# A change to a kernel

A Trainium2 kernel in Tile. Each change is traced through the code before it is run; then its result is given, and at the end why.

## The inputs

From the reference program:

~~~python
D_MODEL = 1024
BATCH = 1
SEQ = 512
DEPTH = 2
HEAD_DIM = 64
CHUNK = 64
FOX_HEADS = 4
FOX_BLOCK = 128
GLA_HEADS = 4
GLA_LOWRANK = 16
GLA_TAU = 16.0
RET_HEADS = 4
ROPE_THETA = 10000.0
SSD_HEADS = 8
SSD_GROUPS = 2
SSD_STATE = 64
SSD_CONV = 4
SSD_INNER = SSD_HEADS * HEAD_DIM
SSD_CONV_CH = SSD_INNER + 2 * SSD_GROUPS * SSD_STATE
FOX_W = FOX_HEADS * HEAD_DIM
GLA_W = GLA_HEADS * HEAD_DIM
RET_W = RET_HEADS * HEAD_DIM
N_BRANCH = 4
FFN_HIDDEN = ((8 * D_MODEL + 3 * 256 - 1) // (3 * 256)) * 256
NORM_EPS = 1e-6
IN_SPLITS = (FOX_W, FOX_W, FOX_W, FOX_HEADS,
             GLA_W, GLA_W, GLA_W, GLA_LOWRANK, GLA_W,
             RET_W, RET_W, RET_W, RET_W,
             SSD_INNER, SSD_CONV_CH, SSD_HEADS,
             N_BRANCH * D_MODEL)
N_IN = sum(IN_SPLITS)
kernel_name = 'hybrid_fox_gla_ret_ssd_trunk'
~~~

The reference program's inputs, by name, type and shape:

~~~text
x: float32 [1, 512, 1024]
positions: int32 [1, 512]
ln1: float32 [2, 1024]
ln2: float32 [2, 1024]
w_in: float32 [2, 1024, 8220]
fox_bf: float32 [2, 4]
fox_qn: float32 [2, 64]
fox_kn: float32 [2, 64]
gla_w2: float32 [2, 16, 256]
gla_b: float32 [2, 256]
gla_norm: float32 [2, 64]
ret_norm: float32 [2, 64]
ssd_conv_w: float32 [2, 4, 768]
ssd_conv_b: float32 [2, 768]
ssd_dt_bias: float32 [2, 8]
ssd_a_log: float32 [2, 8]
ssd_d: float32 [2, 8]
ssd_norm: float32 [2, 512]
w_up_a: float32 [2, 256, 1024]
w_up_b: float32 [2, 256, 1024]
w_up_c: float32 [2, 256, 1024]
w_up_d: float32 [2, 512, 1024]
w_out: float32 [2, 1024, 1024]
w_ffn_in: float32 [2, 1024, 5632]
w_ffn_out: float32 [2, 2816, 1024]
~~~

## The kernel

This version passes the check below. Parts that the changes do not touch are left out, as marked.

~~~python
import math
from contextlib import ExitStack
import numpy as np
import concourse.bass as bass
import concourse.tile as tile
from concourse import mybir
from concourse._compat import with_exitstack
F32 = mybir.dt.float32
F32R = mybir.dt.float32r
I32 = mybir.dt.int32
AF = mybir.ActivationFunctionType
ALU = mybir.AluOpType
AX = mybir.AxisListType
PSUM = bass.MemoryType.PSUM
P = 128
S = 512
D = 1024
KD = D // P
NB = S // P
FFN = 2816
NF = FFN // P
DEPTH = 2
NH = 4
EPS = 1e-6
BIG = -3.0e38
C_FQ, C_FK, C_FV, C_FF = 0, 256, 512, 768
C_GQ, C_GK, C_GV, C_GLR, C_GR = 772, 1028, 1284, 1540, 1556
C_RQ, C_RK, C_RV, C_RG = 1812, 2068, 2324, 2580
C_Z, C_X, C_DT, C_G = 2836, 3348, 4116, 4124
SLAB = 8
AHEAD = 2
WARM = 11
TILE = 5.2
PACE = (5.0, 5.0, 5.0, 8.0)
WIDE = 256 + 28
BLOCKS = 26 * 8 + 24 + 2 * 16 + 32 * 8 + 80 + 64 + 2 * NF * 8 + NF * 8
SLABS = DEPTH * BLOCKS // SLAB
LOGG = np.log(1.0 - 2.0 ** (-5.0 - np.arange(NH, dtype=np.float64)))
def _const_parts():
    i = np.arange(P)
    same = (i[:, None] // 64) == (i[None, :] // 64)
    up = (i[:, None] <= i[None, :]).astype(np.float64)
    perm = np.zeros((P, P))
    for m in range(P):
        if m % 64 < 32:
            perm[m + 32, m] = -1.0
        else:
            perm[m - 32, m] = 1.0
    dret = np.zeros((P, NH, P))
    rel = i[None, :] - i[:, None]
    for h in range(NH):
        dret[:, h, :] = np.where(rel >= 0, np.exp(np.maximum(rel, 0) * LOGG[h]), 0.0) * 0.125
    qdec = np.zeros((P, 2, P))
    for j in range(2):
        for half in range(2):
            qdec[64 * half:64 * half + 64, j, :] = np.exp((i + 1.0) * LOGG[2 * j + half])[None, :]
    kdec = np.exp((P - 1.0 - i)[:, None] * LOGG[None, :]) * 0.125
    inv = (10000.0 ** (-np.arange(32) / 32.0))[i % 32][:, None]
    sgn = np.repeat(np.array([-1.0] * 4 + [1.0] * 8)[None, :], P, 0)
    one = np.ones((P, 1))
    exact = [
        ("uo", np.concatenate([up] + [np.ones((P, P))] * 3, 1)),
        ("lst", (i[:, None] > i[None, :]).astype(np.float64)),
        ("bones", same.astype(np.float64)),
        ("ubd", up * same),
        ("perm", perm),
    ]
    return exact, [
        ("ident", np.eye(P)),
        ("dret", dret.reshape(P, -1)),
        ("qdec", qdec.reshape(P, -1)),
        ("kdec", kdec),
        ("inv", inv),
        ("sgn", sgn),
        ("eps", one * EPS),
        ("one", one),
        ("hpi", one * (math.pi / 2)),
    ]
def _layout(parts):
    off, at = {}, 0
    for n, w in parts:
        off[n] = (at, w)
        at += w
    return off, at
EXACT_OFF, EXACT_N = _layout([(n, a.shape[1]) for n, a in _const_parts()[0]])
CONST_OFF, CONST_N = _layout([(n, a.shape[1]) for n, a in _const_parts()[1]])
PAR_OFF, PAR_N = _layout([
    ("ln1", 8), ("ln2", 8), ("fqn", 1), ("fkn", 1), ("gn", 1), ("rn", 1), ("sn", 4),
    ("cw", 24), ("cb", 6), ("dsk", 4), ("b12", 12), ("alog", 8), ("w2", 256),
])
def _bits8(v):
    m, e = math.frexp(v)
    return math.ldexp(math.floor(m * 256) / 256, e)
def _two_pi_parts():
    r, out = 2 * math.pi, []
    for _ in range(3):
        c = _bits8(r)
        out.append(c)
        r -= c
    return out + [float(np.float32(r))]
@with_exitstack
def trunk(ctx: ExitStack, tc: tile.TileContext, keys, xin, pos, wst, par, ext, cst, out):
    nc = tc.nc
    V, A, G, T = nc.vector, nc.scalar, nc.gpsimd, nc.tensor
    cp = ctx.enter_context(tc.tile_pool(name="cp", bufs=1))
    wp = ctx.enter_context(tc.tile_pool(name="wp", bufs=3))
    bp = ctx.enter_context(tc.tile_pool(name="bp", bufs=1))
    gp = ctx.enter_context(tc.tile_pool(name="gp", bufs=2))
    vp = ctx.enter_context(tc.tile_pool(name="vp", bufs=2))
    tp = ctx.enter_context(tc.tile_pool(name="tp", bufs=34))
    sp = ctx.enter_context(tc.tile_pool(name="sp", bufs=3))
    pm = ctx.enter_context(tc.tile_pool(name="pm", bufs=4, space=PSUM))
    px = ctx.enter_context(tc.tile_pool(name="px", bufs=4, space=PSUM))
    uid = [0]
    def nm(s):
        uid[0] += 1
        return f"{s}{uid[0]}"
    def TT(dtype=F32):
        return tp.tile([P, S], dtype, tag="t", name=nm("t"))
    def MM():
        return pm.tile([P, S], F32, tag="mm", name=nm("mm"))
    def MX():
        return px.tile([P, S], F32, tag="mx", name=nm("mx"))
    def SM(shape, tag, bufs=None):
        return sp.tile(shape, F32, tag=tag, name=nm(tag), bufs=bufs)
    def chunked(ap, n=NB):
        return ap.rearrange("p (c t) -> p c t", c=n)
    def mm(o, l, r, start, stop):
        T.matmul(o, lhsT=l, rhs=r, start=start, stop=stop, skip_group_check=True)
    def mm3(o, l, r, start, stop):
        (lh, ll), (rh, rl) = l, r
        mm(o, lh, rh, start, False)
        mm(o, ll, rh, False, False)
        mm(o, lh, rl, False, stop)
    def mm2(o, l, r, start, stop):
        pairs = [(a, r) for a in l] if isinstance(l, tuple) else [(l, b) for b in r]
        for i, (a, b) in enumerate(pairs):
            mm(o, a, b, start and i == 0, stop and i == 1)
    def split(src, hi, lo):
        A.copy(out=hi, in_=src)
        V.tensor_tensor(out=lo, in0=src, in1=hi.bitcast(F32), op=ALU.subtract)
        return hi, lo
    def split_tile(t):
        return split(t, TT(F32R), TT(F32R))
    def split_small(t, shape, tag):
        return split(t, sp.tile(shape, F32R, tag=tag + "h", name=nm(tag), bufs=1), sp.tile(shape, F32R, tag=tag + "l", name=nm(tag), bufs=1))
    seen = {"set": None, "last": None}
    def order(a, b):
        tc.add_manual_dep(a.ins, b.ins.name, mybir.DependencyInfo(mybir.DependencyClass.NoSync, mybir.DependencyReason.DATA), reason="table")
    def act(out, in_, func, **kw):
        want = {AF.Ln: "natural_log_exp_and_others", AF.Exp: "natural_log_exp_and_others", AF.Silu: "silu_and_others", AF.Sin: "silu_and_others", AF.Sigmoid: "sigmoid_and_others"}.get(func)
        pre = None
        if want and want != seen["set"]:
            pre = A.preload_act_table_set(want)
            if seen["last"] is not None:
                order(pre, seen["last"])
            seen["set"] = want
            seen["pre"] = pre
        i = A.activation(out=out, in_=in_, func=func, **kw)
        if want:
            order(i, seen["pre"])
            seen["last"] = i
        return i
    raw, ready = [], []
    def load():
        n = len(raw)
        if n < SLABS:
            t = wp.tile([P, SLAB * P], F32, tag="wr", name=nm("wr"))
            for h in halves(n):
                nc.sync.dma_start(out=t[:, h], in_=wst[n][:, h])
            raw.append(t)
    def halves(n):
        w = SLAB * P
        return [slice(0, w // 2), slice(w // 2, w)] if n < 2 else [slice(0, w)]
    def convert():
        n = len(ready)
        if n < SLABS:
            hi = wp.tile([P, SLAB * P], F32R, tag="wh", name=nm("wh"))
            lo = wp.tile([P, SLAB * P], F32R, tag="wl", name=nm("wl"))
            for h in halves(n):
                split(raw[n][:, h], hi[:, h], lo[:, h])
            ready.append((hi, lo))
            raw[n] = None
    def ahead(n):
        while len(ready) < min(SLABS, n):
            if len(raw) == len(ready):
                load()
            convert()
    def block(*key, width=1):
        n = len(keys)
        if n % SLAB == 0:
            ahead(n // SLAB + AHEAD)
            if n // SLAB:
                ready[n // SLAB - 1] = None
        for i in range(width):
            keys.append(key[:-1] + (key[-1] + i * P,))
        i = n % SLAB
        hi, lo = ready[n // SLAB]
        sl = slice(i * P, (i + width) * P)
        return hi[:, sl], lo[:, sl]
    def wide(l, k):
        if k % 3 == 0:
            n = len(keys)
            assert n % SLAB == 0
            ahead(n // SLAB + AHEAD)
            keys.extend([("wide", l, k, 0)] * SLAB)
        hi, lo = ready[len(keys) // SLAB - 1]
        sl = slice((k % 3) * WIDE, (k % 3 + 1) * WIDE)
        return hi[:, sl], lo[:, sl]
    x = cp.tile([P, KD, S], F32, name="x")
    pr = cp.tile([P, DEPTH, PAR_N], F32, name="pr")
    nc.sync.dma_start(out=x[:, 0], in_=xin[:, 0])
    nc.scalar.dma_start(out=pr[:, 0], in_=par[:, 0])
    load()
    for a, b in ((1, 2), (2, 4)):
        nc.sync.dma_start(out=x[:, a:b], in_=xin[:, a:b])
    load()
    for a in (4, 6):
        nc.sync.dma_start(out=x[:, a:a + 2], in_=xin[:, a:a + 2])
    load()
    cs = cp.tile([P, CONST_N], F32, name="cs")
    cr = cp.tile([P, EXACT_N], F32R, name="cr")
    posi = cp.tile([P, S], I32, name="posi")
    def constants():
        for o in range(0, EXACT_N, S):
            t = TT()
            nc.scalar.dma_start(out=t, in_=ext[:, o:o + S])
            G.tensor_copy(out=cr[:, o:o + S], in_=t)
        nc.scalar.dma_start(out=cs, in_=cst)
        nc.scalar.dma_start(out=posi, in_=pos)
        nc.scalar.dma_start(out=pr[:, 1:], in_=par[:, 1:])
    warm = TT()
    G.memset(warm, 0.0)
    wps = MM()
    for _ in range(WARM):
        mm(wps[:, :P], warm[:, :P], warm[:, :P], True, True)
    def C(n):
        o, w = CONST_OFF[n]
        return cs[:, o:o + w]
    def R(n):
        o, w = EXACT_OFF[n]
        return cr[:, o:o + w]
    ident = C("ident")
    lst, bones, ubd, perm, uo = (R(n) for n in ("lst", "bones", "ubd", "perm", "uo"))
    U, ones = uo[:, :P], uo[:, P:2 * P]
    Uf = U.bitcast(F32)
    dret = C("dret").rearrange("p (h t) -> p h t", h=NH)
    qdec = C("qdec").rearrange("p (h t) -> p h t", h=2)
    kdec = C("kdec")
    eps, one, hpi = C("eps"), C("one"), C("hpi")
    sbd = cp.tile([P, 7, 2, P], F32, name="sbd")
    G.memset(sbd, 0.0)
    cosT = cp.tile([P, S], F32, name="cosT")
    sinT = cp.tile([P, S], F32, name="sinT")
    def rotary():
        ang = TT()
        V.tensor_copy(out=ang, in_=posi)
        V.tensor_scalar(out=ang, in0=ang, scalar1=C("inv"), scalar2=None, op0=ALU.mult)
        n = TT()
        V.tensor_scalar(out=n, in0=ang, scalar1=1.0 / (2 * math.pi), scalar2=12582912.0, op0=ALU.mult, op1=ALU.add)
        V.tensor_scalar(out=n, in0=n, scalar1=-12582912.0, scalar2=None, op0=ALU.add)
        for c in _two_pi_parts():
            V.scalar_tensor_tensor(out=ang, in0=n, scalar=-c, in1=ang, op0=ALU.mult, op1=ALU.add)
        V.tensor_scalar(out=ang, in0=ang, scalar1=3.1415925, scalar2=-3.1415925, op0=ALU.min, op1=ALU.max)
        act(out=sinT, in_=ang, func=AF.Sin)
        act(out=n, in_=ang, func=AF.Abs)
        act(out=cosT, in_=n, func=AF.Sin, scale=-1.0, bias=hpi)
    def newton(r, total, width, a=None):
        a = TT() if a is None else a
        V.scalar_tensor_tensor(out=a, in0=total, scalar=width * EPS, in1=r, op0=ALU.add, op1=ALU.mult)
        V.scalar_tensor_tensor(out=a, in0=a, scalar=-0.5 / width, in1=r, op0=ALU.mult, op1=ALU.mult)
        V.scalar_tensor_tensor(out=r, in0=a, scalar=1.5, in1=r, op0=ALU.add, op1=ALU.mult)
    def rstd_of(total, width):
        r = TT()
        act(out=r, in_=total, func=AF.Ln, scale=1.0 / width, bias=eps)
        act(out=r, in_=r, func=AF.Exp, scale=-0.5)
        newton(r, total, width)
        return r
    class Norm:
        def __init__(self, gain):
            self.gain = gain
            self.hi = bp.tile([P, KD, S], F32R, tag="xh", name=nm("xh"))
            self.lo = bp.tile([P, KD, S], F32R, tag="xl", name=nm("xl"))
            self.part = []
        def __getitem__(self, k):
            return self.hi[:, k], self.lo[:, k]
        def feed(self, k, squares=True):
            g = self.gain[:, k:k + 1]
            act(out=self.hi[:, k], in_=x[:, k], func=AF.Copy, scale=g)
            V.scalar_tensor_tensor(out=self.lo[:, k], in0=x[:, k], scalar=g, in1=self.hi[:, k].bitcast(F32), op0=ALU.mult, op1=ALU.subtract)
            if squares:
                self.square(k)
        def square(self, k):
            last = k == KD - 1
            sq = TT()
            act(out=sq, in_=x[:, k], func=AF.Square)
            if k < 2:
                self.part.append(sq)
            else:
                e = G if k % 2 else V
                e.tensor_tensor(out=self.part[k % 2], in0=self.part[k % 2], in1=sq, op=ALU.add)
            if last:
                V.tensor_tensor(out=self.part[0], in0=self.part[0], in1=self.part[1], op=ALU.add)
                self.sum = self.part[0]
        def rstd(self, tokens=False):
            ps = MM()
            mm2(ps, ones, split_tile(self.sum), True, True)
            if tokens:
                pt = MM()
# ... lines 310 to 317 left out
    def group(name, l, cols, src, nk, hook=None):
        ps = [MX() for _ in cols]
        for k in range(nk):
            if hook and k == 4:
                hook()
            for i, c in enumerate(cols):
                mm3(ps[i], block(name, l, k, c), src[k], k == 0, k == nk - 1)
        return ps
    def proj(name, l, c, src, nk):
        ps = MM()
        for k in range(nk):
            mm3(ps, block(name, l, k, c), src[k], k == 0, k == nk - 1)
        return ps
    def layer(l, n1):
        def PR(n):
            o, w = PAR_OFF[n]
            return pr[:, l, o:o + w]
        fill = []
        def pull(us):
            while us > 0 and fill:
                cost, f = fill.pop(0)
                f()
                us -= cost
        def drain(gen, us):
            for want in gen:
                pull(us * (1 if want is None else want))
        def mix(a, b):
            n = max(len(a), len(b))
            return [t for i in range(n) for l_ in (a, b) for t in l_[i:i + 1]]
# ... lines 347 to 349 left out
        def conv(i, src):
            c = TT()
            V.tensor_scalar(out=c, in0=src, scalar1=cw[:, 18 + i:19 + i], scalar2=cb[:, i:i + 1], op0=ALU.mult, op1=ALU.add)
            for d in (1, 2, 3):
                kk = 3 - d
                V.scalar_tensor_tensor(out=c[:, d:], in0=src[:, :S - d], scalar=cw[:, kk * 6 + i:kk * 6 + i + 1], in1=c[:, d:], op0=ALU.mult, op1=ALU.add)
            act(out=c, in_=c, func=AF.Silu)
            xs[i] = c
        def scaled(ps, scale=None):
            t = TT()
            if scale is None:
                V.tensor_tensor(out=t, in0=ps, in1=n1.r, op=ALU.mult)
            else:
                V.scalar_tensor_tensor(out=t, in0=ps, scalar=scale, in1=n1.r, op0=ALU.mult, op1=ALU.mult)
            return t
        def first():
            for k in range(KD):
                n1.square(k)
            constants()
# ... lines 369 to 379 left out
        def keep(dst, i, c, scale=None):
            def go():
                dst[i] = scaled(proj("w_in", l, c, n1, KD), scale)
            return TILE, go
        def tokmajor(dst, c):
            st = {}
            def go(half):
                def f():
                    if half == 0:
                        dst.append(vp.tile([P, NB, 256], F32, tag="v", name=nm("v")))
# ... lines 390 to 403 left out
        gv = [vp.tile([P, NB, 256], F32, tag="v", name=nm("v"))]
        glr = SM([P, NB, 16], "glr", 1)
        v12 = SM([P, NB, 12], "v12", 1)
        pw = [MX() for _ in range(NB)]
        for k in range(KD):
# ... lines 409 to 412 left out
        for tb in range(NB):
            rt = n1.rt[:, tb:tb + 1]
            V.scalar_tensor_tensor(out=v12[:, tb], in0=pw[tb][:, 256:268], scalar=rt, in1=PR("b12"), op0=ALU.mult, op1=ALU.add)
            V.tensor_scalar(out=glr[:, tb], in0=pw[tb][:, 268:284], scalar1=rt, scalar2=None, op0=ALU.mult)
            act(out=gv[0][:, tb], in_=pw[tb][:, :256], func=AF.Copy, scale=rt)
        sg = C("sgn").unsqueeze(1).broadcast_to([P, NB, 12])
        V.tensor_tensor(out=v12, in0=v12, in1=sg, op=ALU.mult)
        e12 = SM([P, NB, 12], "e12", 1)
        act(out=e12, in_=v12, func=AF.Abs)
        act(out=e12, in_=e12, func=AF.Exp, scale=-1.0)
        z12 = SM([P, NB, 12], "z12", 1)
        V.tensor_scalar(out=z12, in0=e12, scalar1=2.0, scalar2=None, op0=ALU.add)
        V.reciprocal(out=z12, in_=z12)
        V.tensor_tensor(out=z12, in0=z12, in1=e12, op=ALU.mult)
        V.tensor_tensor(out=e12, in0=z12, in1=z12, op=ALU.mult)
        acc = SM([P, NB, 12], "acc12", 1)
        V.tensor_scalar(out=acc, in0=e12, scalar1=2.0 / 17, scalar2=None, op0=ALU.mult)
        for d in (15, 13, 11, 9, 7, 5, 3):
            V.scalar_tensor_tensor(out=acc, in0=acc, scalar=2.0 / d, in1=e12, op0=ALU.add, op1=ALU.mult)
        V.scalar_tensor_tensor(out=acc, in0=acc, scalar=2.0, in1=z12, op0=ALU.add, op1=ALU.mult)
        s12 = SM([P, NB, 12], "s12", 1)
        V.scalar_tensor_tensor(out=s12, in0=v12, scalar=0.0, in1=acc, op0=ALU.max, op1=ALU.add)
        lf = SM([P, NB, 4], "lf", 1)
        V.tensor_scalar(out=lf, in0=s12[:, :, :4], scalar1=-1.0, scalar2=None, op0=ALU.mult)
        dt = s12[:, :, 4:]
        ea = SM([P, 8], "ea", 1)
        act(out=ea, in_=PR("alog"), func=AF.Exp)
        dta = SM([P, NB, 8], "dta", 1)
        V.scalar_tensor_tensor(out=dta, in0=dt, scalar=-1.0, in1=ea.unsqueeze(1).broadcast_to([P, NB, 8]), op0=ALU.mult, op1=ALU.mult)
        glrT = SM([32, S], "glrT", 1)
        G.memset(glrT, 1.0)
        ps = MX()
        for tb in range(NB):
            T.transpose(ps[:16, tb * P:(tb + 1) * P], glr[:, tb], ident)
        A.copy(out=glrT[:16], in_=ps[:16])
        lfp = SM([P, NB, 4], "lfp", 1)
        V.memset(lfp[:, 0], 0.0)
        for tb in range(1, NB):
            V.tensor_tensor(out=lfp[:, tb], in0=lfp[:, tb - 1], in1=lf[:, tb - 1], op=ALU.add)
        lfs = split_small(lf, [P, NB, 4], "lfs")
        dts = split_small(dta, [P, NB, 8], "dts")
        def headnorm(pos_, gain, gates_, res):
            sq = []
            for po in pos_:
                t = TT()
                act(out=t, in_=po, func=AF.Square)
                sq.append(split_tile(t))
            yield
            pn, r = [], []
            for q in sq:
                ps = MX()
                mm2(ps, bones, q, True, True)
                pn.append(ps)
            yield
            for ps in pn:
                t = TT()
                act(out=t, in_=ps, func=AF.Ln, scale=1.0 / 64, bias=eps)
                r.append(t)
            for j, t in enumerate(r):
                act(out=t, in_=t, func=AF.Exp, scale=-0.5)
                newton(t, pn[j], 64)
                V.scalar_tensor_tensor(out=t, in0=pos_[j], scalar=gain, in1=t, op0=ALU.mult, op1=ALU.mult)
                V.tensor_tensor(out=t, in0=t, in1=gates_[j], op=ALU.mult)
                res[j] = split_tile(t)
        yd = [None] * 4
        def ssd():
            Bt, Ct = xs[4], xs[5]
            pw = MX()
            dflat = tuple(t.rearrange("p c h -> p (c h)") for t in dts)
            mm2(pw[:, :32], lst, dflat, True, True)
            mm2(pw[:, 32:64], ones, dflat, True, True)
            wend = SM([P, NB, 8], "wend", 1)
            act(out=wend.rearrange("p c h -> p (c h)"), in_=pw[:, :32], func=AF.Exp)
            dec = SM([P, NB, 4], "dec", 1)
            ptot = pw[:, 32:64].rearrange("p (c g r) -> p c g r", c=NB, g=2)
            for g in range(2):
                act(out=dec[64 * g:64 * g + 64], in_=ptot[64 * g:64 * g + 64, :, g], func=AF.Exp)
            cbm = []
            for g in range(2):
                ps = MX()
                gs = slice(64 * g, 64 * g + 64)
                for c in range(NB):
                    ts = slice(c * P, (c + 1) * P)
                    mm(ps[:, ts], Bt[gs, ts], Ct[gs, ts], True, True)
                t = TT()
                V.tensor_tensor(out=chunked(t), in0=chunked(ps), in1=Uf.unsqueeze(1).broadcast_to([P, NB, P]), op=ALU.mult)
                cbm.append(t)
            yield
            ps = MX()
            for c in range(NB):
                T.transpose(ps[:, c * P:(c + 1) * P], Bt[:, c * P:(c + 1) * P], ident)
            btok = TT()
            A.copy(out=btok, in_=ps)
            lws = [None]
            for c in range(1, NB):
                t = TT()
                G.tensor_copy(out=t.rearrange("p (r g n) -> p r g n", r=4, g=2), in_=dta[:, c].rearrange("p (g r) -> p r g", g=2).unsqueeze(3).broadcast_to([P, 4, 2, 64]))
                lws.append(t)
            xdt, xdw = [], []
            for c in range(NB):
                ps = MX()
                for i in range(4):
                    T.transpose(ps[:, i * P:(i + 1) * P], xs[i][:, c * P:(c + 1) * P], ident)
                t = TT()
                V.tensor_tensor(out=chunked(t, 8), in0=chunked(ps, 8), in1=dt[:, c].unsqueeze(2).broadcast_to([P, 8, 64]), op=ALU.mult)
                xdt.append(t)
                if c < NB - 1:
                    w = TT()
                    G.tensor_tensor(out=chunked(w, 8), in0=chunked(t, 8), in1=wend[:, c].unsqueeze(2).broadcast_to([P, 8, 64]), op=ALU.mult)
                    xdw.append(w)
                if c % 2:
                    yield
            hst = [None] * NB
            hp = [TT(), TT()]
            prev = None
            for c in range(NB - 1):
                ps = MX()
                for g in range(2):
                    gs = slice(64 * g, 64 * g + 64)
                    mm(ps[gs, :256], btok[:, c * P + 64 * g:c * P + 64 * g + 64], xdw[c][:, g * 256:(g + 1) * 256], True, True)
                t = hp[c // 2][:, (c % 2) * 256:(c % 2 + 1) * 256]
                if prev is None:
                    V.tensor_copy(out=t, in_=ps[:, :256])
                else:
                    V.tensor_tensor(out=chunked(t, 4), in0=chunked(prev, 4), in1=dec[:, c].unsqueeze(2).broadcast_to([P, 4, 64]), op=ALU.mult)
                    V.tensor_tensor(out=t, in0=t, in1=ps[:, :256], op=ALU.add)
                prev = t
                hst[c + 1] = t
            ce = []
            for r in range(4):
                ps = MX()
                for c in range(1, NB):
                    mm(ps[:, c * P:(c + 1) * P], lws[c][:, r * P:(r + 1) * P], Uf, True, True)
                t = TT()
                act(out=t[:, P:], in_=ps[:, P:], func=AF.Exp)
                G.tensor_tensor(out=t[:, P:], in0=t[:, P:], in1=Ct[:, P:], op=ALU.mult)
                ce.append(t)
                if r % 2:
                    yield
            for i in range(4):
                yd[i] = TT()
            def spread(hf, g):
                us = []
                for cc in range(2):
                    c = 2 * hf + cc
                    u = []
                    for e, src in zip((V, G), dts):
                        t = TT(F32R)
                        e.tensor_tensor(out=chunked(t), in0=Uf.unsqueeze(1).broadcast_to([P, 4, P]), in1=src[:, c, 4 * g:4 * g + 4].bitcast(F32).unsqueeze(2).broadcast_to([P, 4, P]), op=ALU.mult)
                        u.append(t)
                    us.append(tuple(u))
                return us
            def decays(hf, g, us):
                ms = []
                for cc in range(2):
                    c = 2 * hf + cc
                    ps = MX()
                    mm2(ps, lst, us[cc], True, True)
                    t = TT()
                    act(out=t, in_=ps, func=AF.Exp)
                    V.tensor_tensor(out=chunked(t), in0=chunked(t), in1=cbm[g][:, c * P:(c + 1) * P].unsqueeze(1).broadcast_to([P, 4, P]), op=ALU.mult)
                    ms.append(t)
                return ms
            def output(hf, g, ms):
                gs = slice(64 * g, 64 * g + 64)
                po = MX()
                pv = po.rearrange("p (i c t) -> p i c t", i=2, c=2)
                for cc in range(2):
                    c = 2 * hf + cc
                    for ii in range(2):
                        for hh in range(2):
                            r = 2 * ii + hh
                            hd = 4 * g + r
                            o = pv[64 * hh:64 * hh + 64, ii, cc]
                            mm(o, xdt[c][:, hd * 64:(hd + 1) * 64], ms[cc][:, r * P:(r + 1) * P], True, c == 0)
                            if c > 0:
                                mm(o, hst[c][gs, r * 64:(r + 1) * 64], ce[r][gs, c * P:(c + 1) * P], False, True)
                for ii in range(2):
                    i = 2 * g + ii
                    ts = slice(hf * 256, hf * 256 + 256)
                    V.scalar_tensor_tensor(out=yd[i][:, ts], in0=xs[i][:, ts], scalar=PR("dsk")[:, i:i + 1], in1=po[:, ii * 256:(ii + 1) * 256], op0=ALU.mult, op1=ALU.add)
            units = [(hf, g) for hf in range(2) for g in range(2)]
            us = spread(*units[0])
            ms = None
            for n in range(5):
                nxt = decays(*units[n], us) if n < 4 else None
                if n < 3:
                    us = spread(*units[n + 1])
                yield
                if n:
                    output(*units[n - 1], ms)
                ms = nxt
            for i in range(4):
                G.tensor_tensor(out=yd[i], in0=yd[i], in1=sz[i], op=ALU.mult)
            yield
            tot = []
            for g in range(2):
# ... lines 610 to 615 left out
                tot.append(split_tile(sq[0]))
            yield
            pn = []
            for g in range(2):
                ps = MX()
                mm2(ps, ones, tot[g], True, True)
                pn.append(ps)
            yield
            for g in range(2):
                r = rstd_of(pn[g], 256)
                for ii in range(2):
                    i = 2 * g + ii
                    V.scalar_tensor_tensor(out=yd[i], in0=yd[i], scalar=PR("sn")[:, i:i + 1], in1=r, op0=ALU.mult, op1=ALU.mult)
                    yd[i] = split_tile(yd[i])
        gq, gk = [None] * 2, [None] * 2
        gates = {}
        yb = [None] * 2
        def gla():
            la, pl = [], []
            for half in range(2):
                ps = MX()
                pv = ps.rearrange("p (c n) -> p c n", c=2)
                for b in range(2):
                    tb = 2 * half + b
                    mm(pv[:, b], glrT[:17, tb * P:(tb + 1) * P], PR("w2")[:17], True, True)
                pl.append(ps)
                t = TT()
                act(out=t, in_=ps, func=AF.Abs)
                la.append(t)
            for t in la:
                act(out=t, in_=t, func=AF.Exp, scale=-1.0)
            for h_, t in enumerate(la):
                act(out=t, in_=t, func=AF.Ln, bias=one)
                V.scalar_tensor_tensor(out=t, in0=pl[h_], scalar=0.0, in1=t, op0=ALU.min, op1=ALU.subtract)
                la[h_] = t
            yield 2
            qd, ki, ke, dcs = [], [], [], []
            for j in range(2):
                ps = MX()
                for tb in range(NB):
                    o = (tb % 2) * 256 + j * P
                    mm(ps[:, tb * P:(tb + 1) * P], la[tb // 2][:, o:o + P], ubd.bitcast(F32), True, True)
                e = TT()
                act(out=e, in_=ps, func=AF.Exp, scale=1.0 / 16)
# ... lines 660 to 662 left out
                V.tensor_tensor(out=en, in0=gk[j], in1=en, op=ALU.mult)
                bl = SM([P, 8], "bl", 2)
                p8 = ps.rearrange("p (n t) -> p n t", n=8)
                V.tensor_copy(out=bl, in_=p8[:, :, 63])
                dc = SM([P, 8], "dc", 2)
                act(out=dc, in_=bl, func=AF.Exp, scale=1.0 / 16)
                V.tensor_tensor(out=e.rearrange("p (n t) -> p n t", n=8), in0=bl.unsqueeze(2).broadcast_to([P, 8, 64]), in1=p8, op=ALU.subtract)
                act(out=e, in_=e, func=AF.Exp, scale=1.0 / 16)
                G.tensor_tensor(out=e, in0=gk[j], in1=e, op=ALU.mult)
# ... lines 672 to 674 left out
                dcs.append(dc)
            yield
            at = {}
            for j in range(2):
                for half in range(2):
                    hs = slice(64 * half, 64 * half + 64)
                    ps = MX()
                    for tb in range(NB):
                        ts = slice(tb * P, (tb + 1) * P)
                        mm(ps[:, ts], ki[j][hs, ts], qd[j][hs, ts], True, True)
                    t = TT()
                    tv, pv = chunked(t), chunked(ps)
                    G.memset(tv[:64, :, 64:], 0.0)
                    A.copy(out=tv[:64, :, :64], in_=pv[:64, :, :64])
                    V.tensor_copy(out=tv[64:], in_=pv[64:])
                    G.affine_select(out=t, in_=t, pattern=[[0, NB], [1, P]], compare_op=ALU.is_ge, fill=0.0, base=0, channel_multiplier=-1)
                    at[j, half] = t
                yield
            kt = []
            for j in range(2):
                ps = MX()
                for tb in range(NB):
                    T.transpose(ps[:, tb * P:(tb + 1) * P], ke[j][:, tb * P:(tb + 1) * P], ident)
                t = TT()
                A.copy(out=t, in_=ps)
                kt.append(t)
            yield
            pk = [MX(), MX()]
            for par_ in range(2):
# ... lines 704 to 738 left out
        def ret():
# ... lines 740 to 757 left out
            for j in range(2):
                for half in range(2):
                    hs = slice(64 * half, 64 * half + 64)
                    ps = MX()
                    for tb in range(NB):
                        ts = slice(tb * P, (tb + 1) * P)
                        mm(ps[:, ts], rk[j][hs, ts], rq[j][hs, ts], True, True)
                    t = TT()
                    V.tensor_tensor(out=chunked(t), in0=chunked(ps), in1=dret[:, 2 * j + half].unsqueeze(1).broadcast_to([P, NB, P]), op=ALU.mult)
                    ms[j, half] = t
                yield
            kt = []
            for j in range(2):
                ps = MX()
                for tb in range(NB):
                    T.transpose(ps[:, tb * P:(tb + 1) * P], rk[j][:, tb * P:(tb + 1) * P], ident)
                t = TT()
                V.tensor_tensor(out=t.rearrange("p (c h n) -> p c h n", c=NB, h=2), in0=ps.rearrange("p (c h n) -> p c h n", c=NB, h=2), in1=kdec[:, 2 * j:2 * j + 2].unsqueeze(1).unsqueeze(3).broadcast_to([P, NB, 2, 64]), op=ALU.mult)
                kt.append(t)
            yield
            ps = MX()
            pv = ps[:, :384].rearrange("p (c j n) -> p c j n", c=3, j=2)
            for c in range(3):
                for j in range(2):
                    for half in range(2):
                        hd = 2 * j + half
                        mm(pv[64 * half:64 * half + 64, c, j], kt[j][:, c * P + 64 * half:c * P + 64 * half + 64], rv[0][:, c, hd * 64:(hd + 1) * 64], True, True)
            for c in range(3):
                for half in range(2):
                    hs = slice(64 * half, 64 * half + 64)
                    if c == 0:
                        V.tensor_copy(out=sbd[hs, 0, :, hs], in_=pv[hs, 0])
                    else:
                        for j in range(2):
                            V.scalar_tensor_tensor(out=sbd[hs, c, j, hs], in0=sbd[hs, c - 1, j, hs], scalar=float(np.exp(P * LOGG[2 * j + half])), in1=pv[hs, c, j], op0=ALU.mult, op1=ALU.add)
            yield
            pos_ = []
            for j in range(2):
                po = MX()
                for c in range(NB):
                    ts = slice(c * P, (c + 1) * P)
                    for half in range(2):
                        hd = 2 * j + half
                        mm(po[64 * half:64 * half + 64, ts], rv[0][:, c, hd * 64:(hd + 1) * 64], ms[j, half][:, ts], c == 0, False)
                    if c > 0:
                        mm(po[:, ts], sbd[:, c - 1, j], qd[j][:, ts], False, c == NB - 1)
                pos_.append(po)
            yield
            yield from headnorm(pos_, PR("rn"), gates["r"][2:], yc)
        fq, fk, fv = [None] * 2, [None] * 2, []
        ya = [None] * 2
        fsq = []
        def fox_squares():
            for t in fq + fk:
                u = TT()
                act(out=u, in_=t, func=AF.Square)
                fsq.append(split_tile(u))
        def fox():
            g8 = SM([P, 1], "g8", 1)
            V.tensor_scalar(out=g8, in0=PR("fqn"), scalar1=0.125, scalar2=None, op0=ALU.mult)
            ps = MX()
            mm(ps[:, :16], Uf, lf.rearrange("p c h -> p (c h)"), True, False)
            mm(ps[:, :16], ones.bitcast(F32), lfp.rearrange("p c h -> p (c h)"), False, True)
            cq = SM([P, 16], "cq", 1)
            V.tensor_copy(out=cq, in_=ps[:, :16])
            ck = []
            for hd in range(NH):
                ps = MX()
                for tb in range(NB):
                    mm2(ps[:, tb * P:], tuple(t[:, tb, hd:hd + 1].broadcast_to([P, P]) for t in lfs), uo[:, :(NB - tb) * P], tb == 0, tb == NB - 1)
                t = TT()
                A.copy(out=t, in_=ps)
                ck.append(t)
            yield
            qk = fq + fk
            pn = []
            for q in fsq:
                ps = MX()
                mm2(ps, bones, q, True, True)
                pn.append(ps)
            rs_ = []
            for ps in pn:
                u = TT()
                act(out=u, in_=ps, func=AF.Ln, scale=1.0 / 64, bias=eps)
                rs_.append(u)
            for i, u in enumerate(rs_):
                act(out=u, in_=u, func=AF.Exp, scale=-0.5)
                newton(u, pn[i], 64)
                V.scalar_tensor_tensor(out=qk[i], in0=qk[i], scalar=g8 if i < 2 else PR("fkn"), in1=u, op0=ALU.mult, op1=ALU.mult)
            yield 2
            stk = {}
            def stack(j, half):
                a, b = (slice(0, 64), slice(64, 128)) if half == 0 else (slice(64, 128), slice(0, 64))
                q2, kh, kl = TT(F32R), TT(F32R), TT(F32R)
                A.copy(out=q2[a], in_=fq[j][a])
                V.tensor_tensor(out=q2[b], in0=fq[j][a], in1=q2[a].bitcast(F32), op=ALU.subtract)
                A.copy(out=kh[a], in_=fk[j][a])
                V.tensor_tensor(out=kl[a], in0=fk[j][a], in1=kh[a].bitcast(F32), op=ALU.subtract)
                A.copy(out=kh[b], in_=kh[a].bitcast(F32))
                V.tensor_copy(out=kl[b], in_=kl[a].bitcast(F32))
                stk[2 * j + half] = (q2, kh, kl)
            def score(j, half, qb):
                hd = 2 * j + half
                hs = slice(64 * half, 64 * half + 64)
                W = (qb + 1) * P
                ps = MX()
                q2, kh, kl = stk[hd]
                mm(ps[:, :W], q2[:, qb * P:W], kh[:, :W], True, False)
                mm(ps[:, :W], q2[:, qb * P:W], kl[:, :W], False, True)
                z = TT()
                V.scalar_tensor_tensor(out=z[:, :W], in0=ps[:, :W], scalar=cq[:, qb * 4 + hd:qb * 4 + hd + 1], in1=ck[hd][:, :W], op0=ALU.add, op1=ALU.subtract)
                G.affine_select(out=z[:, qb * P:W], in_=z[:, qb * P:W], pattern=[[-1, P]], compare_op=ALU.is_ge, fill=BIG, base=0, channel_multiplier=1)
                mx = SM([P, 1], "fmx", 4)
                V.tensor_reduce(out=mx, in_=z[:, :W], axis=AX.X, op=ALU.max, negate=True)
                rs = SM([P, 1], "frs", 4)
                act(out=z[:, :W], in_=z[:, :W], func=AF.Exp, bias=mx, accum_out=rs)
                V.reciprocal(out=rs, in_=rs)
                V.tensor_scalar(out=z[:, :W], in0=z[:, :W], scalar1=rs, scalar2=None, op0=ALU.mult)
                return z
            def value(j, half, qb, z, po):
                hd = 2 * j + half
                W = (qb + 1) * P
                ps = MX()
                for kb in range(qb + 1):
                    T.transpose(ps[:, kb * P:(kb + 1) * P], z[:, kb * P:(kb + 1) * P], ident)
                pt = TT()
                A.copy(out=pt[:, :W], in_=ps[:, :W])
                for kb in range(qb + 1):
                    mm(po[64 * half:64 * half + 64, qb * P:W], fv[0][:, kb, hd * 64:(hd + 1) * 64], pt[:, kb * P:(kb + 1) * P], kb == 0, kb == qb)
            for half in range(2):
                stack(0, half)
# ... lines 889 to 909 left out
        def silus(cols):
            tiles = []
            gates["r"] = tiles
            def go(i, c):
                def f():
                    tiles.append(scaled(proj("w_in", l, c, n1, KD)))
                    if i == len(cols) - 1:
                        for t in tiles:
                            act(out=t, in_=t, func=AF.Silu)
                return f
            return [(TILE, go(i, c)) for i, c in enumerate(cols)]
        def gate_quad(b, q):
            st = {}
            def go(i):
                def f():
                    if i == 0:
                        st["t"] = gp.tile([P, 4, S], F32, tag="g", name=nm("g"))
                        gates.setdefault(b, []).append(st["t"])
                    ps = proj("w_in", l, C_G + b * D + (4 * q + i) * P, n1, KD)
                    V.tensor_tensor(out=st["t"][:, i], in0=ps, in1=n1.r, op=ALU.mult)
                    if i == 3:
                        act(out=st["t"], in_=st["t"], func=AF.Sigmoid)
                return f
# ... lines 933 to 950 left out
        def up_of(b, q):
            ys_, name = {0: (ya, "w_up_a"), 1: (yb, "w_up_b"), 2: (yc, "w_up_c"), 3: (yd, "w_up_d")}[b]
            return ups(b, ys_, name, q, b == 3, b == 0)
# ... lines 954 to 969 left out
        def resid(ps, d, norm):
            V.tensor_tensor(out=x[:, d], in0=ps, in1=x[:, d], op=ALU.add)
            if norm is not None:
                norm.feed(d)
            else:
                nc.sync.dma_start(out=out[:, d], in_=x[:, d])
        m = merged
        for i, ps in enumerate(group("w_out", l, [P * d for d in range(4)], m, KD)):
# ... lines 978 to 982 left out
        HF = NF // 2
        for hf in range(2):
            acts = []
            def swiglu(pg, pu):
                a, u = TT(), TT()
                V.tensor_tensor(out=a, in0=pg, in1=n2.r, op=ALU.mult)
                V.tensor_tensor(out=u, in0=pu, in1=n2.r, op=ALU.mult)
                act(out=a, in_=a, func=AF.Silu)
                G.tensor_tensor(out=a, in0=a, in1=u, op=ALU.mult)
                acts.append(split_tile(a))
# ... lines 993 to 1006 left out
            def done(ps, d):
                if hf == 0:
                    V.tensor_tensor(out=x[:, d], in0=ps, in1=x[:, d], op=ALU.add)
                else:
                    resid(ps, d, nn)
# ... lines 1012 to 1032 left out
def _params(inp):
    f = np.float32
    par = np.zeros((P, DEPTH, PAR_N), f)
    def put(l, n, a):
        o, w = PAR_OFF[n]
        par[:a.shape[0], l, o:o + w] = a
    def col(v):
        return v.reshape(-1, P).T
    for l in range(DEPTH):
        put(l, "ln1", col(inp["ln1"][l]))
        put(l, "ln2", col(inp["ln2"][l]))
        for n, s in (("fqn", "fox_qn"), ("fkn", "fox_kn"), ("gn", "gla_norm"), ("rn", "ret_norm")):
            put(l, n, np.tile(inp[s][l], 2)[:, None])
        put(l, "sn", col(inp["ssd_norm"][l]))
        put(l, "cw", np.concatenate([col(inp["ssd_conv_w"][l][k]) for k in range(4)], 1))
        put(l, "cb", col(inp["ssd_conv_b"][l]))
        put(l, "dsk", col(np.repeat(inp["ssd_d"][l], 64)))
        put(l, "b12", np.repeat(np.concatenate([inp["fox_bf"][l], inp["ssd_dt_bias"][l]])[None], P, 0))
        put(l, "alog", np.repeat(inp["ssd_a_log"][l][None], P, 0))
        put(l, "w2", np.concatenate([inp["gla_w2"][l], inp["gla_b"][l][None]], 0))
    return par
def kernel(**inputs):
    import concourse.bacc as _bacc
    from concourse.bass_utils import run_bass_kernel_spmd as _run
    inp = {n: np.asarray(a) for n, a in inputs.items()}
    nc = _bacc.Bacc("TRN2", target_bir_lowering=False, num_devices=1)
    shapes = {
        "x": ((P, KD, S), F32), "pos": ((P, S), I32), "wst": ((SLABS, P, SLAB * P), F32),
        "ext": ((P, EXACT_N), F32), "par": ((P, DEPTH, PAR_N), F32), "cst": ((P, CONST_N), F32),
    }
    aps = {n: nc.dram_tensor(f"in_{n}_dram", list(s), t, kind="ExternalInput").ap() for n, (s, t) in shapes.items()}
    out = nc.dram_tensor("out_0_dram", [P, KD, S], F32, kind="ExternalOutput").ap()
    keys = []
    with tile.TileContext(nc, schedule_with_timeline_sim=True) as tc:
        trunk(tc, keys, aps["x"], aps["pos"], aps["wst"], aps["par"], aps["ext"], aps["cst"], out)
    w = inp["w_in"]
    wide = np.concatenate([w[:, :, C_GV:C_GV + 256], w[:, :, C_FF:C_FF + 4], w[:, :, C_DT:C_DT + 8], w[:, :, C_GLR:C_GLR + 16]], 2)
    wst = np.zeros((SLABS, P, SLAB, P), np.float32)
    for n, (name, l, k, c) in enumerate(keys):
        if name == "wide":
            nk = min(3, KD - k)
            v = wide[l, k * P:(k + nk) * P].reshape(nk, P, WIDE).transpose(1, 0, 2).reshape(P, nk * WIDE)
            wst[n // SLAB].reshape(P, -1)[:, :nk * WIDE] = v
        else:
            wst[n // SLAB, :, n % SLAB] = inp[name][l, k * P:(k + 1) * P, c:c + P]
    arrays = {
        "x": inp["x"][0].T.reshape(KD, P, S).transpose(1, 0, 2),
        "pos": np.repeat(inp["positions"].astype(np.int32, copy=False), P, 0),
        "wst": wst.reshape(SLABS, P, SLAB * P),
        "par": _params(inp),
        "ext": np.concatenate([a for _, a in _const_parts()[0]], 1).astype(np.float32),
        "cst": np.concatenate([a for _, a in _const_parts()[1]], 1).astype(np.float32),
    }
    r = _run(nc, [{f"in_{n}_dram": np.ascontiguousarray(a) for n, a in arrays.items()}], core_ids=[0])
    o = np.asarray(r.results[0]["out_0_dram"])
    return np.ascontiguousarray(o.transpose(1, 0, 2).reshape(D, S).T)[None]
~~~

## The check

Each version is built for the chip and then run in the instruction-level simulator with its race detector on. The run must end, and the outputs must be finite and agree with the reference within bounds. A version can fail by a data race, a semaphore race, a deadlock, NaN or inf, wrong values, a read of memory that it has not written, or a refusal by the build. The simulator fills memory that was never written with NaN and refuses most reads of bytes that still belong to an earlier tile. Tile gives a tile its slot at its first write; tiles of one tag take their slots in the order in which the code first writes them, while other ready work may be reordered; a deadlock over slots is found when the kernel is built. The race detector takes semaphore waits and drains, with what follows from them, as order. Queue order serves between TensorE's matmuls and transposes, except in the row-tile case below; on another engine it does not order a compute instruction's write after an earlier compute instruction's read, whatever the distance. It also counts as data races, when nothing orders them, two engines on one PSUM bank and 32-partition quadrant, reads included; two matmuls from different row tiles of one tiling mode into one bank and quadrant; and two Pool instructions in which different Q7 cores both read or both write the same 16 partitions, the cores being counted from each operand's start partition. A wait on an engine's compute instruction covers its earlier compute instructions. Most reads of SBUF or PSUM bytes last written under another tensor's name are refused, padding included.

## Change 1, to the kernel above

~~~diff
--- before.py
+++ after.py
@@ -107,7 +107,7 @@
     bp = ctx.enter_context(tc.tile_pool(name="bp", bufs=1))
     gp = ctx.enter_context(tc.tile_pool(name="gp", bufs=2))
     vp = ctx.enter_context(tc.tile_pool(name="vp", bufs=2))
-    tp = ctx.enter_context(tc.tile_pool(name="tp", bufs=34))
+    tp = ctx.enter_context(tc.tile_pool(name="tp", bufs=28))
     sp = ctx.enter_context(tc.tile_pool(name="sp", bufs=3))
     pm = ctx.enter_context(tc.tile_pool(name="pm", bufs=4, space=PSUM))
     px = ctx.enter_context(tc.tile_pool(name="px", bufs=4, space=PSUM))
~~~

### Trace

1. The diff has one hunk. It lowers `bufs` of pool `tp` from 34 to 28. That pool serves `TT()` only, through tag "t": [P, 512] tiles of 4-byte elements, 2 KiB per partition. No PSUM bank, shape, index or hand-written semaphore changes.

2. Space: 34 x 2 KiB = 68 KiB becomes 28 x 2 KiB = 56 KiB. SBUF use falls by 12 KiB, so the change cannot cause a lack of room. No operand changes, so every engine rule stays as it was.

3. Could fewer slots race or leave stale bytes? A slot is handed on only after all accessors of the old tile, and the waits are generated from those accesses. Values do not depend on the slot number. What remains is whether the slots suffice.

4. Feed-forward part: `HF = NF // 2` is 11 and `acts.append(split_tile(a))` keeps two tiles each. At the eleventh call 20 are held, plus `a`, `u`, `hi`, `lo` and `n2.r`, which makes 25. In the second half, 22 held tiles plus the next norm's two `part` tiles and one `sq` also make 25. Both fit into 28.

5. `ssd`, start: `xs` 6, `sz` 4, `n1.r` 1, `cbm` 2, `btok` 1, `lws` 3, `xdt` 4 and `xdw` 3 make 24. `hp` brings 26. The matmuls into PSUM release `xdw`, `btok` and Bt without a new "t" tile, so this part alone goes through.

6. `ssd`, unit loop: `xs[0..3]` 4, `sz` 4, `n1.r` 1, `cbm` 2, `xdt` 4, `hp` 2 and `ce` 4 make 21. `yd[i] = TT()` takes no slot until `output` writes it, so those four do not count yet.

7. Trip n = 1: `decays` adds two `ms` tiles beside the two of unit 0, and `spread(*units[2])` adds four. That is 21 + 2 + 2 + 4 = 29, above 28. Does this alone lock? The matmuls of `output(*units[0], ms)` need only tiles already written and a `po` bank, so they can run earlier and release two `ms` tiles. The count of 29 is not yet a cycle.

8. Trip n = 2, going into n = 3: with unit 1's matmuls done, `xdt[0]` and `xdt[1]` are free, while `yd[0]` and `yd[1]` are held; `cbm[0]` has its last reader in `decays(*units[2])`, so the base is 20. Unit 2's `ms` makes 22. The next decay product needs both tiles of one pair, `u.append(t)` for V and G, which makes 24. Can `output` of unit 2 run first to free `ms`? Its `po` comes from tag "mx" after the two `ps` of `decays(*units[3], us)`, and those need the spread tiles. Tag order forbids that escape. So at most 28 - 24 = 4 other "t" tiles may be alive here, and at `spread(*units[2])` of step 7, with both `cbm` tiles held, at most 28 - (21 + 2 + 2) = 3.

9. What else is alive? `drain` calls `pull` at each yield, and `pull` runs fill units. `keep` ends in `dst[i] = scaled(...)`, and `silus` in `tiles.append(scaled(...))`; each leaves a "t" tile until its mixer reads it. `gq` and `gk` are 4, `gates["r"]` supplies `[2:]` to retention, so at least 4 there, and `fq` and `fk` are 4. `ssd` yields over a dozen times, and one `TILE` costs 5.2 against paces of 5 to 8, so about a dozen projections can be pulled. Eight may be `gate_quad` work in pool `gp`; the next mixer's four would exceed three. The lines that set the fill order are left out, so the exact number cannot be fixed.

10. Later, `fox`: `fq`/`fk` 4, `ck` 4, one pair of `stack` calls 6, `n1.r` 1, then `z`, `pt` and the `ya` results. `merged` feeds `w_out` over KD = 8 blocks, and its representation is partly left out. If eight accumulators are "t" tiles, this gives 23 before `z` and `pt`. A pending four-tile `yc` or `yb` gives 27. Those cannot simply leave early: their up projections use tag "mm" with 4 banks, and evacuating a bank can need a further "t" tile in order. This is a second tight place.

11. Other consumers: `headnorm` and the gla temporaries are transient and mostly release through PSUM products. They add pressure to the kept projections but give no separate certain count.

12. Weighing: space, races and values close. The printed `ssd` loop leaves room for three carried tiles, while its fill mechanism is made to prepare at least four for the next mixer. The first fault forecast is a slot cycle in tag "t", found when the kernel is built. Doubt remains because the fill list is not printed; for a pass, the unit loop's spread tiles would be the riskiest access.

Verdict before the run: it deadlocks (chance of passing: 27 in 100).

### Result

The version deadlocked.

~~~text
DeadlockException: Deadlock detected!
Tile lfp1294_7502 (needed by I-7503, InstMemset from kernel.py::449) is waiting for a slot of tag 'lfp' of pool 'sp' (bufs=1); all of that tag's slots are held by lfp109_754.
Tile glrT1292_7494 (needed by I-7495, InstMemset from kernel.py::443) is waiting for a slot of tag 'glrT' of pool 'sp' (bufs=1); all of that tag's slots are held by glrT107_746.
Tile g81679_9574 (needed by I-9575, InstTensorScalarPtr from kernel.py::817) is waiting for a slot of tag 'g8' of pool 'sp' (bufs=1); all of that tag's slots are held by g8494_2826.
Tile t187_1071 (needed by I-1072, InstTensorTensor from kernel.py::561) is waiting for a slot of tag 't' of pool 'tp' (bufs=28); all of that tag's slots are held by t118_782, t120_789, t125_822, t132_842, t135_851, t141_886, t143_893, t146_902, t151_935, t152_937, t153_938, t158_957, t160_964, t165_998, t167_1004, t169_1011, t174_1045, t184_1062, t186_1068, t38_309, t62_442, t63_445, t68_482, t69_485, t74_522, t75_525, t80_562, t81_565.
Tile mm234_1318 (needed by I-1325, InstMatmult from kernel.py::129) is waiting for a slot of tag 'mm' of pool 'pm' (bufs=4); all of that tag's slots are held by mm191_1079, mm204_1132, mm218_1200, mm228_1266.
Tile wh255_1428 (needed by I-1430, InstTensorCopy from kernel.py::140) is waiting for a slot of tag 'wh' of pool 'wp' (bufs=3); all of that tag's slots are held by wh230_1269, wh236_1321, wh242_1377.
Tile wr287_1631 (needed by I-1632, InstDMACopy from kernel.py::170) is waiting for a slot of tag 'wr' of pool 'wp' (bufs=3); all of that tag's slots are held by wr254_1426, wr279_1517, wr282_1571.
If the tiles on a line above must be live at the same time, raise bufs= for their tag or give some of them another tag.
  line 1066, in kernel: with tile.TileContext(nc, schedule_with_timeline_sim=True) as tc:
~~~

## Why change 1 failed

Another version passed the same check. Against the failing version (the hunks that bear on the fault; 10 others are left out):

~~~diff
--- before.py
+++ after.py
@@ -107,7 +111,7 @@
     bp = ctx.enter_context(tc.tile_pool(name="bp", bufs=1))
     gp = ctx.enter_context(tc.tile_pool(name="gp", bufs=2))
     vp = ctx.enter_context(tc.tile_pool(name="vp", bufs=2))
-    tp = ctx.enter_context(tc.tile_pool(name="tp", bufs=28))
+    tp = ctx.enter_context(tc.tile_pool(name="tp", bufs=34))
     sp = ctx.enter_context(tc.tile_pool(name="sp", bufs=3))
     pm = ctx.enter_context(tc.tile_pool(name="pm", bufs=4, space=PSUM))
     px = ctx.enter_context(tc.tile_pool(name="px", bufs=4, space=PSUM))
~~~

Tag "t" of pool `tp` has 28 slots, and the blocked tile t187 is the first tile written by `e.tensor_tensor(...)` in `spread(*units[1])`, on trip n = 0.

The 28 holders are, by the order of their names (likely, since the message gives no roles):
- four `xs`, four `sz` and `n1.r`: 9
- `cbm` 2, `xdt` 4, `hp` 2, `ce` 4 and unit 0's `ms` 2: 14
- t125, t141, t151, t165 and t174, the results of projections pulled at the five yields before the unit loop: 5

Unit 0's `ms` leave only after `output(*units[0], ms)`. Its `po` is an "mx" tile, first written after both `ps` of `decays(*units[1], us)`, and those need the spread tiles that have no slot. The pulled tiles wait for a later mixer. The `mm` banks cannot drain either, because their evacuations write "t" tiles that come after t187 in tag order. The weight slots queue behind that.

The rule is that tiles of one tag are first written in code order. It comes from the check's text, and the message names the full tag. The repair's `bufs=34` supplies six more slots and cures the shortage. The same spread and unit loop stand in the passing kernel, where the 34 slots protected them.

On a chip. The build stops while the instructions are being ordered, so no program exists and nothing reaches a chip.

The trace in hindsight. Steps 8 and 9 decided it: a full tag "t" in the unit loop, caused by carried fill tiles. Step 7 holds for its trip: unit 0's `po` follows both `ps` of `decays(*units[1], us)` but precedes those of unit 2, so its matmuls can run before the tiles of `spread(*units[2])` are written. Step 8's room of 3 at `spread(*units[2])` also holds, and so do its base of 20 and room of 4 at `spread(*units[3])`, since `yd[2]` and `yd[3]` are first written only after the tiles of `spread(*units[3])`. What the trace missed is that the same count, 21 + 2 + 2 = 25 with room for 3, already applies to `spread(*units[1])`. The lock came sooner, at n = 0, where 21 + 2 + 5 = 28. The result settles the count left open in step 9 as five carried tiles (likely). Step 9 rested on the unprinted fill order, and step 10 on left-out lines; its tight place stays not run.

To carry over. When `bufs` of a shared tag is lowered, count the live tiles at each generator's first tight point, including results pulled in at every earlier yield, and test each supposed early release against the first-write order of its PSUM tag.
